# A change to a kernel

A Trainium2 kernel in raw Bass for eight cores. Each change is traced through the code before it is run; then its result is given, and at the end why.

## The inputs

From the reference program:

~~~python
D_MODEL = 1024
BATCH = 8
SEQ = 8192
DEPTH = 2
DEC_BATCH = 32
DEC_SEQ = 64
PAST_LEN = 4096
CHUNK = 64
MLP_CHUNK = 128
HEAD_DIM = 64
D_A = 512
N_HEADS_A = D_A // HEAD_DIM
D_B = 256
POOL_WINDOWS = (2, 4, 8, 16)
N_POOL_GROUPS = len(POOL_WINDOWS)
POOL_GROUP_DIM = D_B // N_POOL_GROUPS
POOL_STATE = max(POOL_WINDOWS) - 1
D_C = 256
N_HEADS_C = D_C // HEAD_DIM
CONV_W = 3
D_MIX = D_A + D_B + D_C
D_IN = 2 * D_A + D_B + 3 * D_C
D_FF = -(-8 * D_MODEL // (3 * 256)) * 256
ALPHA = (2 * DEPTH) ** 0.25
BETA = (8 * DEPTH) ** -0.25
LN_EPS = 1e-5
kernel_name = 'hybrid_stream_gmlp_pool_shortconv_step'
def setup_inputs(seed: int = 0) -> dict:
    key = jax.random.key(seed)
    ks = jax.random.split(key, 24)
    f32 = jnp.float32
    nrm = lambda k, shp, sc: jax.random.normal(k, shp, f32) * sc
    return {
        'x_prompt': nrm(ks[0], (BATCH, SEQ, D_MODEL), 1.0),
        'x_sample': nrm(ks[1], (DEC_BATCH, DEC_SEQ, D_MODEL), 1.0),
        'state_pool': nrm(ks[2], (DEPTH, DEC_BATCH, POOL_STATE, D_B), 1.0),
        'state_conv': nrm(ks[3], (DEPTH, DEC_BATCH, CONV_W - 1, D_C), 1.0),
        'ln_mix_g': 1.0 + nrm(ks[4], (DEPTH, D_MODEL), 0.02),
        'ln_mix_b': nrm(ks[5], (DEPTH, D_MODEL), 0.02),
        'w_in': nrm(ks[6], (DEPTH, D_MODEL, D_IN), D_MODEL ** -0.5),
        'v_norm_g': 1.0 + nrm(ks[7], (DEPTH, D_A), 0.02),
        'v_norm_b': nrm(ks[8], (DEPTH, D_A), 0.02),
        'w_spatial': nrm(ks[9], (DEPTH, N_HEADS_A, MLP_CHUNK, MLP_CHUNK), MLP_CHUNK ** -0.5),
        'b_spatial': 1.0 + nrm(ks[10], (DEPTH, N_HEADS_A, MLP_CHUNK), 0.02),
        'w_pool': nrm(ks[11], (DEPTH, N_POOL_GROUPS, POOL_GROUP_DIM, POOL_GROUP_DIM), POOL_GROUP_DIM ** -0.5),
        'pool_scale': 1.0 + nrm(ks[12], (DEPTH, D_B), 0.1),
        'conv_w': nrm(ks[13], (DEPTH, CONV_W, D_C), CONV_W ** -0.5),
        'w_out': nrm(ks[14], (DEPTH, D_MIX, D_MODEL), BETA * D_MIX ** -0.5),
        'ln_ffn_g': 1.0 + nrm(ks[15], (DEPTH, D_MODEL), 0.02),
        'ln_ffn_b': nrm(ks[16], (DEPTH, D_MODEL), 0.02),
        'w_gate': nrm(ks[17], (DEPTH, D_MODEL, D_FF), D_MODEL ** -0.5),
        'w_up': nrm(ks[18], (DEPTH, D_MODEL, D_FF), D_MODEL ** -0.5),
        'w_down': nrm(ks[19], (DEPTH, D_FF, D_MODEL), BETA * D_FF ** -0.5),
    }
~~~

## The kernel

This version passes the check below. Parts that the changes do not touch are left out, as marked.

~~~python
import bisect
import collections
import contextlib
import numpy as np
import concourse.bass as bass
import concourse.mybir as mybir
from concourse.bass_utils import run_bass_kernel_spmd
F32 = mybir.dt.float32
BF16 = mybir.dt.bfloat16
F16 = mybir.dt.float16
AF = mybir.ActivationFunctionType
ALU = mybir.AluOpType
D = 1024
DFF = 2816
NK = 8
NFC = 22
NFP = 11
ALPHA = float(4 ** 0.25)
EPS = 1e-5
NSLOT = 12
GFIRST = 4
NIN, NIO, NDNU = 16, 24, 42
# ... lines 23 to 28 left out
P_GM, P_BM, P_GF, P_BF, P_PS, P_CW, P_VG, P_VB = 0, 8, 16, 24, 32, 34, 40, 44
P_LAYER = 48
# ... lines 31 to 40 left out
class Sched:
# ... lines 42 to 48 left out
    def add(self, eng, fn, reads=(), writes=(), dma_chan=None):
        op = _Op(eng, fn, dma_chan is not None, dma_chan)
        op.idx = self.n
        self.n += 1
        deps = {}
        res = self.res
        def dep(o, raw):
            if (not o.is_dma) and (not op.is_dma) and o.eng == op.eng and op.eng == "pe":
                return
            deps[o.idx] = o
        for k in reads:
            st = res.get(k)
            if st is None:
                st = res[k] = [{}, {}]
            for o in st[0].values():
                dep(o, True)
        for k in writes:
            st = res.get(k)
            if st is None:
                st = res[k] = [{}, {}]
            for o in st[1].values():
                dep(o, False)
            for o in st[0].values():
                dep(o, False)
        tok = ("dma", dma_chan) if op.is_dma else eng
        for k in reads:
            res[k][1][tok] = op
        for k in writes:
            st = res[k]
            if st[1]:
                st[0] = {tok: op}
                st[1] = {}
            else:
                st[0][tok] = op
        op.deps = list(deps.values())
        if op.is_dma:
            c = self.chan_count.get(dma_chan, 0) + 1
            self.chan_count[dma_chan] = c
            op.sig = c
        self.ops[eng].append(op)
        return op
# ... lines 90 to 129 left out
    def emit(self, final_wait_eng="sp"):
# ... lines 131 to 144 left out
        with contextlib.ExitStack() as st:
            esem = {e: st.enter_context(nc.semaphore("s_" + e)) for e in self.ENGS}
# ... lines 147 to 174 left out
class Bg:
    def __init__(self):
        self.tasks = []
        self.credit = 0.0
        self.now = 0.0
    def add(self, task):
        self.tasks.append(task)
    def _step(self):
        task = self.tasks[0]
        kind, cost, fn = task.steps.pop(0)
        if kind != "p":
            fn()
        if not task.steps:
            self.tasks.pop(0)
    def advance(self, pe_us, dve_us, kinds="daA"):
        self.now += pe_us
        self.credit = max(min(self.credit + pe_us - dve_us, 2.0), -6.0)
        left = {k: 1 for k in kinds}
        while self.tasks:
            task = self.tasks[0]
            kind, cost, fn = task.steps[0]
            if kind == "p":
                if task.until is None:
                    task.until = self.now + cost
                if self.now < task.until:
                    return
                task.until = None
            elif kind != "x":
                if not left.get(kind):
                    return
                if kind == "d":
                    if self.credit <= 0:
                        return
                    self.credit -= cost
                left[kind] -= 1
            self._step()
    def finish(self, task):
        while task.steps:
            self._step()
class Task:
    def __init__(self, steps):
        self.steps = steps
        self.until = None
def build(npt):
    W = widths(npt)
# ... lines 220 to 222 left out
    def din(name, shape):
        return nc.dram_tensor(name, shape, F32, kind="ExternalInput").ap()
    def dout(name, shape):
        return nc.dram_tensor(name, shape, F32, kind="ExternalOutput").ap()
# ... lines 227 to 231 left out
    wiof = din("wiof", [2, NIO, 128, 1024])
    wsf = din("wsf", [2, 33, 2, 128, 1024])
    wst = din("wst", [2, 128, 8, 128])
    bsp = din("bsp", [2, 2, 4, 128])
    wpl = din("wpl", [2, 64, 4, 64])
    cst = din("cst", [128, 34])
    yp = dout("yp", [nt, 128, NK, 512])
    o_pool_p = dout("o_pool_p", [2, 128, 2, 15])
    o_pool_s = dout("o_pool_s", [2, 128, 2, 60])
    o_conv_p = dout("o_conv_p", [2, 128, 2, 2])
    o_conv_s = dout("o_conv_s", [2, 128, 2, 8])
    o_v = dout("o_v", [2, 256, 512])
    wio = nc.dram_tensor("wio", [2, NIO, 128, 1024], BF16).ap()
    wgu = nc.dram_tensor("wgu", [2, NFP, 7, 128, 1024], F16).ap()
    wdn = nc.dram_tensor("wdn", [2, 7, 6, 128, 2, 512], F16).ap()
    rs = nc.dram_tensor("rs", [2, 2, 128, NK, 512], F32).ap()
    mid = nc.dram_tensor("mid", [nt, 128, NK, 512], F32).ap()
# ... lines 249 to 252 left out
    yb = [sb("yA", [128, NK, 512], F32), sb("yB", [128, NK, 512], F32)]
# ... lines 254 to 256 left out
    stg = sb("stg", [128, 8, 512], F16)
    s5 = sb("s5", [128, 2, 512], F32)
    s11 = sb("s11", [128, 2, 512], F32)
    s12 = sb("s12", [128, 2, 512], F32)
# ... lines 261 to 266 left out
    wsP = sb("wsP", [128, 16, 128], BF16)
    bmP = sb("bmP", [128, 8, 128], F32)
    wpbd = sb("wpbd", [128, 4, 128], BF16)
    ones = sb("ones", [128, 128], BF16)
    cst_sb = sb("cst_sb", [128, 34], F32)
    pv = sb("pv", [128, 2 * P_LAYER], F32)
    av = sb("av", [128, 2 * P_LAYER], F32)
    a0 = sb("a0", [128, 2], F32)
    epst = sb("epst", [128, 1], F32)
    ptail = sb("ptail", [128, 2, 2, 15], F32)
    ctail = sb("ctail", [128, 2, 2, 2], F32)
    vst = sb("vst", [128, 4, 6], F32)
    vmv = sb("vmv", [128, 4, 2], F32)
    vrs = sb("vrs", [128, 4], F32)
# ... lines 281 to 287 stand in the diff
    def alloc(seed=0):
        assert banks
        for _ in range(len(banks)):
            b = banks.popleft()
            if width[b] >= seed:
                return b
            banks.append(b)
        b = banks.popleft()
        S.add("pe", lambda e: e.matmul(ps[:, b, :], lhsT=ones[:], rhs=wsP[:, 0:4, :].rearrange("p a b -> p (a b)"), start=True, stop=True),
              reads=["ones", ("wsP", 0)], writes=[PS(b)])
        wrote(b, 512)
        return b
    def release(b):
        assert b not in banks
        banks.append(b)
    def wrote(b, n):
        width[b] = n
    def PS(b):
        return ("ps", b)
    def hkeys(off, nbytes):
        return [("H", g) for g in range(off // 512, (off + nbytes - 1) // 512 + 1)]
    def hview(off, n, dt):
        size = 4 if dt == F32 else 2
        a = hid[:, off // 2:(off + n * size) // 2]
        return a if dt == F16 else a.bitcast(dt)
    class R:
# ... lines 314 to 319 left out
        def k(self, i):
            return hkeys(self.off + i * self.step, self.step)
        def all(self):
            return hkeys(self.off, self.nbytes)
# ... lines 324 to 326 left out
    def scratch(T, mixed=False):
# ... lines 328 to 336 left out
        c.parts = []
        for c0, n, nseg in ((0, 128, 1), (128, 256, 4)) if mixed else ((0, T, 1),):
# ... lines 339 to 360 left out
    def make_item(p, l):
        it = Item()
        it.p, it.l, it.seq, it.N = p, l, p + l * np_, W[p]
        it.par, N = it.seq % 2, W[p]
        it.tiles = []
# ... lines 366 to 374 left out
        it.x = lambda h, a, b: xtb[it.par][h][:, a:b, 0:N]
        it.XK = lambda h, a, b: [("xt", it.par, h, k) for k in range(a, b)]
        it.t = lambda w, a, b: tx[:, 4 * w + a:4 * w + b, 0:N]
        it.TK = lambda w, a, b: [("T", 4 * w + k) for k in range(a, b)]
        h5 = hid[:].rearrange("p (k s c) -> p k s c", k=NFP, s=5)
        it.h = lambda s, a, b: h5[:, a:b, s, 0:N]
        it.HK = lambda s, a, b: sum([hkeys(k * 5120 + s * 1024, 1024) for k in range(a, b)], [])
        it.yh = lambda h, d: yb[h][:, d, 0:N]
        it.YH = lambda h, d: [("y", h, d)]
# ... lines 384 to 389 left out
    for o in order:
        stg_, who, l = o[:3]
        if stg_ == "in":
            seq += [("io", l, u) for u in range(NIN)]
        elif stg_ == "out":
            seq += [("io", l, u) for u in range(NIN, NIO)]
        elif stg_ == "gu" and item(who, l).seq < PLAIN_GU:
            seq += [("pg", l, fp, q) for fp in range(o[3], o[4]) for q in range(4)]
        elif stg_ == "gu":
            seq += [("gu", l, fp, p) for fp in range(o[3], o[4]) for p in GU_ORDER]
        elif stg_ == "dn" and item(who, l).seq < PLAIN_DN:
            seq += [("pd", l, mh, kh, v) for mh in range(2) for kh, v in plain_order()]
        elif stg_ == "dn":
            seq += [("dn", l, u) for u in range(NDNU)]
# ... lines 404 to 433 stand in the diff
            else:
                at(n - 6, cast)
            return
        if kind == "io":
            u = seq[n][2]
            dst, src, keys = ring[:, s_, :], wio[l, u], [("wio", l, u)]
        elif kind == "gu":
            fp, p = seq[n][2:]
            dst, src, keys = ring[:, s_, :].bitcast(F16), wgu[l, fp, p], [("wg", l, fp, p)]
        elif kind == "pg":
# ... lines 444 to 446 left out
            S.add("pool", lambda e: e.dma_start(out=ring[:, s_, :].bitcast(F16).rearrange("p (c q) -> p c q", c=2), in_=src),
                  writes=[("ring", s_)], dma_chan=("wp", s_))
            return
        elif kind == "pd":
# ... lines 451 to 454 left out
            S.add("pool", lambda e: e.dma_start(out=ring[:, s_, 0:nc_ * 512].bitcast(F16).rearrange("p (c q) -> p c q", c=nc_), in_=src),
                  writes=[("ring", s_)], dma_chan=("wp", s_))
            return
        else:
# ... lines 459 to 463 left out
            keys = [("wd", l, p, c) for c in range(2 * v, 2 * v + nc_)]
        assert all(k in S.res for k in keys), seq[n]
        S.add("sp", lambda e: e.dma_start(out=dst, in_=src), reads=keys, writes=[("ring", s_)], dma_chan=("w", s_))
    plan = []
    def at(n, fn):
        st["at"] += 1
        bisect.insort(plan, (n, st["at"], fn))
# ... lines 471 to 478 left out
    def unit(kind, i=0):
        n = st["n"] + i
        assert n < st["ld"] and seq[n][0] == kind, (n, seq[n], kind)
        r = ring[:, n % NSLOT, :]
        return (r if kind == "io" else r.bitcast(F16)), ("ring", n % NSLOT)
    def pdma(fn, reads=(), writes=(), eng="sp"):
        st["pr"] += 1
        return S.add(eng, fn, reads=list(reads), writes=list(writes), dma_chan=("pr", st["pr"]))
    def bdma(fn, writes):
        S.add("act", fn, writes=writes, dma_chan="bsp")
    yev = {0: [], 1: []}
    for o in order:
        if o[0] == "out":
            yev[o[3]].append(("io", o[1], o[2]))
        elif o[0] == "dn":
            for h in range(2):
                yev[h].append(("dn", o[1], o[2]))
    def y_load(h, ev, d0, d1):
        kind, p, l = ev
        N, par = W[p], item(p, l).par
        if kind == "io":
            src, rd = (mid[2 * p + h], [("mid", 2 * p + h, d) for d in range(d0, d1)]) if l else (xp[2 * p + h], [])
        else:
            src, rd = rs[par, h], [("rs", par, h, d) for d in range(d0, d1)]
        S.add("sp", lambda e: e.dma_start(out=yb[h][:, d0:d1, 0:N], in_=src[:, d0:d1, 0:N]), reads=rd,
# ... lines 504 to 513 stand in the diff
        return yev[h][i + 1] if i + 1 < len(yev[h]) else None
    def load_xt(tl, l, seen=()):
        src = mid if l else xp
        for k in range(0, NK, 2):
            S.add("pool", lambda e, k=k: e.dma_start(out=tl.xt[:, k:k + 2, :].bitcast(BF16), in_=src[tl.t][:, k:k + 2, 0:tl.T]),
                  reads=[("mid", t, d) for t in ([tl.t] if l else []) + list(seen) for d in range(NK)], writes=tl.XT(k) + tl.XT(k + 1), dma_chan=("xt", tl.par, tl.h, k))
    wsTmp = tx[:, 0:4, :].rearrange("p a b -> p (a b)").bitcast(BF16).rearrange("p (h c) -> p h c", h=16)
    bmTmp = tx[:, 4:8, :].rearrange("p a b -> p (a b)").bitcast(F32).rearrange("p (h c) -> p h c", h=8)
    WST = [[("T", 0), ("T", 1)], [("T", 2), ("T", 3)]]
    BMT = [[("T", 4), ("T", 5)], [("T", 6), ("T", 7)]]
# ... lines 524 to 534 stand in the diff
    S.add("dve", lambda e: e.memset(a0[:, 1:2], 0.0), writes=["a0"])
    S.add("dve", lambda e: e.memset(ptail[:], 0.0), writes=["ptail0", "ptail1"])
    S.add("dve", lambda e: e.memset(ctail[:], 0.0), writes=["ctail0", "ctail1"])
    def first_x(tl, eng):
        for k in range(NK):
            S.add(eng, lambda e, k=k: e.tensor_copy(out=tl.xt[:, k, :].bitcast(BF16), in_=yb[tl.h][:, k, :]),
                  reads=[("y", tl.h, k)], writes=tl.XT(k))
    first_x(PI[0][0].tiles[0], "dve")
# ... lines 543 to 576 stand in the diff
            at(20 + 16 * h, lambda h=h: load_xt(PI[0][1].tiles[h], 0))
    def back(l, c, eng, p0, p1, src, keys, buf=0):
        if c < 22:
            fp, half = c // 2, c % 2
            dst = wgu[l, fp, p0:p1, :, half * 512:(half + 1) * 512].rearrange("c p q -> p c q")
# ... lines 582 to 586 left out
        S.add(eng, lambda e: e.dma_start(out=dst, in_=src), reads=sum(keys, []), writes=wk, dma_chan=("pw", eng, buf, p0))
    def prep(l, c, buf):
        A22, A21, A11, A12, Q2, Q3, Q1, Q4 = range(8)
        ap, K = ((stg, "stg"), (tx, "T"))[buf]
# ... lines 591 to 593 left out
        def add(o, x, y, op):
            S.add("pool", lambda e: e.tensor_tensor(out=ap[:, o, :], in0=ap[:, x, :], in1=ap[:, y, :], op=op),
                  reads=[(K, x), (K, y)], writes=[(K, o)])
        def wb(i, p0, p1):
            back(l, c, "pool", p0, p1, ap[:, i:i + p1 - p0, :], [[(K, q)] for q in range(i, i + p1 - p0)], buf)
# ... lines 599 to 623 left out
    steps = [f for c in range(33) for f in prep(1, c, 0)]
    for i, f in enumerate(steps):
        at(n0 + (n1 - n0) * i // len(steps), f)
    def fold_v_bias(l, var):
        BM = [("bm", l_, v, hh, i) for l_ in range(2) for v in range(2) for hh in range(2) for i in range(2)]
        w, wk = (wsTmp, WST[l] + [("wsTd", l_, g) for l_ in range(2) for g in range(2)]) if var else (wsP[:], [("wsP", l)])
        bm = bmTmp if var else bmP[:]
        for q in range(2):
# ... lines 632 to 636 left out
            for hq in range(4):
                h = 4 * q + hq
                j, hh = h // 2, h % 2
                pr = slice(hh * 64, (hh + 1) * 64)
# ... lines 641 to 649 left out
    def fold_pool(l, d):
        n = st["n"] + d
        s_ = n % NSLOT
# ... lines 653 to 668 left out
    lnt = {0: None, 1: None}
    def stats(tl, which, l, d, first, e2):
        T, s = tl.T, tl.slot
        _, ab, key = residual(which, l)
        y = tl.y(d)
        o2, k2 = (S2[:, s, 0:T], ("S2", s)) if first else (sq[:, d % 2, 0:T], ("sq", d % 2))
        S.add("act", lambda e: e.activation(out=o2, in_=y, func=AF.Square, bias=ab(d)), reads=tl.Y(d) + [key], writes=[k2])
        if first:
            S.add("dve", lambda e: e.tensor_scalar(out=S1[:, s, 0:T], in0=y, scalar1=ab(d), scalar2=None, op0=ALU.add),
                  reads=tl.Y(d) + [key], writes=[("S1", s)])
        else:
            S.add("dve", lambda e: e.scalar_tensor_tensor(out=S1[:, s, 0:T], in0=y, scalar=ab(d), in1=S1[:, s, 0:T], op0=ALU.add, op1=ALU.add),
                  reads=tl.Y(d) + [key, ("S1", s)], writes=[("S1", s)])
            S.add(e2, lambda e: e.tensor_tensor(out=S2[:, s, 0:T], in0=S2[:, s, 0:T], in1=o2, op=ALU.add), reads=[("S2", s), k2], writes=[("S2", s)])
    def ln_task(tl, which, l):
        T, s = tl.T, tl.slot
        _, ab, key = residual(which, l)
        g0 = l * P_LAYER + (P_GM if which == "mix" else P_GF)
        final = which == "ffn"
        bk = {}
        def high():
# ... lines 690 to 693 left out
        def total():
# ... lines 695 to 700 left out
        def mean():
            S.add("act", lambda e: e.activation(out=mu[:, 0:T], in_=ps[:, bk[0], 0:T], func=AF.Copy, scale=1.0 / D), reads=[PS(bk[0])], writes=["mu"])
            S.add("act", lambda e: e.activation(out=rsd[:, 0:T], in_=ps[:, bk[0], 0:T], func=AF.Square, scale=1.0 / D), reads=[PS(bk[0])], writes=["rsd"])
        def var():
            S.add("dve", lambda e: e.scalar_tensor_tensor(out=rsd[:, 0:T], in0=ps[:, bk[1], 0:T], scalar=1.0 / D, in1=rsd[:, 0:T],
                                                          op0=ALU.mult, op1=ALU.subtract), reads=[PS(bk[1]), "rsd"], writes=["rsd"])
# ... lines 707 to 711 left out
        def norm(d):
            y = tl.y(d)
            g = pv[:, g0 + d:g0 + d + 1]
            b_ = pv[:, g0 + 8 + d:g0 + 8 + d + 1]
            def f():
                S.add("dve", lambda e: e.scalar_tensor_tensor(out=y, in0=y, scalar=ab(d), in1=mu[:, 0:T], op0=ALU.add, op1=ALU.subtract),
                      reads=tl.Y(d) + [key, "mu"], writes=tl.Y(d))
                S.add("pool", lambda e: e.tensor_tensor(out=y, in0=y, in1=rsd[:, 0:T], op=ALU.mult), reads=tl.Y(d) + ["rsd"], writes=tl.Y(d))
            def h():
                if final:
                    S.add("act", lambda e: e.activation(out=y, in_=y, func=AF.Identity, scale=g, bias=b_), reads=tl.Y(d) + ["pv"], writes=tl.Y(d))
                else:
                    S.add("act", lambda e: e.activation(out=tl.xt[:, d, 0:T], in_=y, func=AF.Identity, scale=g, bias=b_),
                          reads=tl.Y(d) + ["pv"], writes=tl.XT(d))
# ... lines 726 to 732 stand in the diff
            fs = [norm(d)[i] for d in (2 * k, 2 * k + 1)]
            return lambda: [f() for f in fs]
        put_ = [("d", 1.5 * T / 512, two(k, 0)) for k in range(4)]
        act = [("a", 1.6, two(k, 1)) for k in range(4)]
        nop = ("x", 0.0, lambda: None)
        out, back = [nop] * 4, [nop] * 4
# ... lines 739 to 745 stand in the diff
                out[k] = ("x", 0.0, lambda d=d: y_keep(tl, d - 2, d + 2))
# ... lines 747 to 758 stand in the diff
            S.add("dve", lambda e: e.tensor_tensor(out=out, in0=a, in1=b, op=ALU.subtract), reads=ak + bk, writes=ok)
        for k in range(0, 4, 2):
            def f(k=k):
                op(it.t(0, k, k + 2), it.TK(0, k, k + 2), it.x(1, k, k + 2), it.XK(1, k, k + 2), it.x(0, k, k + 2), it.XK(0, k, k + 2))
                op(it.t(1, k, k + 2), it.TK(1, k, k + 2), it.x(1, 4 + k, 6 + k), it.XK(1, 4 + k, 6 + k), it.t(0, k, k + 2), it.TK(0, k, k + 2))
# ... lines 764 to 766 left out
            steps += [("d", 1.4 * it.N / 512, f), ("d", 1.4 * it.N / 512, g)]
        return Task(steps)
    def stage_in(tl, l):
        T, nch, mixed = tl.T, tl.T // 128, tl.mixed
        c_ = SCM if mixed else SCP[T]
        AE = eng2(tl.it, l, 2)
        pc = l * P_LAYER
        xt = (lambda k, a, b: tl.xt[:, k, a:b].bitcast(BF16))
        first_tile = tl.t == 0 and l == 0
        def own(q):
            if q.sample:
                return c_.ws.ap, c_.ws.all(), c_.bm.ap, c_.bm.all()
            return wsP[:, 8 * l:8 * l + 8, :], [("wsP", l)], bmP[:, 4 * l:4 * l + 4, :], [("bmat", l, 0)]
# ... lines 780 to 783 left out
        def seg(q, ap2d):
            return ap2d.rearrange("p (s q) -> p s q", s=q.nseg)
        def of(q, ap2d):
            return seg(q, ap2d[:, q.c0:q.c0 + q.n])
        def xb(q, j, a, n):
            return seg(q, q.xbuf.ap[:, j, 0:LP(q)])[:, :, a:a + n]
        def zb(q, j, a, n):
            return seg(q, q.zbuf.ap[:, j, 0:LC(q)])[:, :, a:a + n]
# ... lines 792 to 830 left out
        for c in range(nch):
# ... lines 832 to 834 left out
            if mixed and c:
# ... lines 836 to 838 left out
                S.add("dve", lambda e, z=z: e.tensor_tensor(out=z, in0=z, in1=c_.vrow.ap[:, 0, :], op=ALU.mult),
# ... lines 840 to 842 left out
                S.add("sp", lambda e, c=c, z=z: e.dma_start(out=o_v[l, (c - 1) * 128:c * 128, :], in_=z), reads=zk, dma_chan=("ov", c))
            release(b)
        for q in c_.parts:
            if q.sample:
                for j in range(2):
                    S.add("act", lambda e, q=q, j=j: e.copy(out=xb(q, j, 0, 15), in_=seg(q, c_.st1.ap[:, j, 0:60])), reads=c_.st1.all(), writes=q.xbuf.k(j))
                    S.add("act", lambda e, q=q, j=j: e.copy(out=zb(q, j, 0, 2), in_=seg(q, c_.st2.ap[:, j, 0:8])), reads=c_.st2.all(), writes=q.zbuf.k(j))
            else:
                S.add("act", lambda e, q=q: e.copy(out=q.xbuf.ap[:, :, 0:15], in_=ptail[:, l, :, :]), reads=["ptail%d" % l], writes=q.xbuf.all())
                S.add("act", lambda e, q=q: e.copy(out=q.zbuf.ap[:, :, 0:2], in_=ctail[:, l, :, :]), reads=["ctail%d" % l], writes=q.zbuf.all())
        def fm_group():
            w, wk = unit("io")
            b = alloc()
            for kc in range(NK):
                S.add("pe", lambda e, kc=kc, b=b, w=w: e.matmul(ps[:, b, 0:T], lhsT=w[:, kc * 128:(kc + 1) * 128],
                                                                rhs=xt(kc, 0, T), start=(kc == 0), stop=(kc == 7)),
                      reads=tl.XT(kc) + [wk], writes=[PS(b)])
            wrote(b, T)
# ... lines 861 to 887 stand in the diff
            return q.xbuf.ap[:, j, :], q.pscr.ap[:, 0, :], q.pscr.ap[:, 1, :], q.xbuf.k(j), q.pscr.k(0), q.pscr.k(1)
        def pool_sums(j):
            for q in c_.parts:
                X, A, B, XK, AK, BK = pool_views(q, j)
                n = LP(q)
                S.add(AE, lambda e, X=X, A=A, n=n: e.tensor_tensor(out=A[:, 1:n], in0=X[:, 1:n], in1=X[:, 0:n - 1], op=ALU.add), reads=XK, writes=AK)
                if j == 1:
                    S.add(AE, lambda e, A=A, B=B, n=n: e.tensor_tensor(out=B[:, 3:n], in0=A[:, 3:n], in1=A[:, 1:n - 2], op=ALU.add), reads=AK, writes=BK)
                    S.add(AE, lambda e, A=A, B=B, n=n: e.tensor_tensor(out=A[:, 7:n], in0=B[:, 7:n], in1=B[:, 3:n - 4], op=ALU.add), reads=BK, writes=AK)
        def pool_diff(j):
            for q in c_.parts:
# ... lines 899 to 902 left out
                S.add("dve", lambda e, A=A, B=B, n=n, o=o, w=w: e.scalar_tensor_tensor(out=B[:, o:n], in0=A[:, o - w:n - w], scalar=msk[:, j:j + 1], in1=A[:, o:n],
                                                                                       op0=ALU.mult, op1=ALU.add), reads=AK + ["cst"], writes=BK)
                df = c_.cat.ap[:, 4 + j, :]
                S.add("dve", lambda e, q=q, B=B, n=n, df=df: e.scalar_tensor_tensor(
                    out=of(q, df), in0=seg(q, B[:, 0:n])[:, :, 15:], scalar=rw[:, j:j + 1], in1=xb(q, j, 15, q.seglen),
                    op0=ALU.mult, op1=ALU.subtract), reads=BK + XK + ["cst"], writes=c_.cat.k(4 + j))
# ... lines 909 to 915 left out
        def gate_c(j):
            b = fm_group()
            for q in c_.parts:
                S.add("dve", lambda e, q=q: e.tensor_tensor(out=zb(q, j, 2, q.seglen), in0=zb(q, j, 2, q.seglen), in1=of(q, ps[:, b, :]), op=ALU.mult),
                      reads=[PS(b)] + q.zbuf.k(j), writes=q.zbuf.k(j))
            release(b)
            for q in c_.parts:
                S.add("act", lambda e, q=q: e.activation(out=of(q, c_.ybuf.ap[:, j, :]), in_=zb(q, j, 0, q.seglen), func=AF.Copy, scale=cw(0, j)),
                      reads=q.zbuf.k(j) + ["pv"], writes=c_.ybuf.k(j))
        def conv(j):
            for q in c_.parts:
                yv = of(q, c_.ybuf.ap[:, j, :])
                for k in (1, 2):
                    S.add("dve", lambda e, q=q, k=k, yv=yv: e.scalar_tensor_tensor(out=yv, in0=zb(q, j, k, q.seglen), scalar=cw(k, j), in1=yv, op0=ALU.mult, op1=ALU.add),
                          reads=q.zbuf.k(j) + c_.ybuf.k(j) + ["pv"], writes=c_.ybuf.k(j))
# ... lines 931 to 935 left out
        def spatial(j):
            bz = alloc()
            for q in c_.parts:
                ws, WS, _, _ = own(q)
                for c in range(q.c0 // 128, (q.c0 + q.n) // 128):
                    for hh in range(2):
                        h = 2 * j + hh
                        S.add("pe", lambda e, c=c, hh=hh, h=h, ws=ws: e.matmul(
                            ps[hh * 64:(hh + 1) * 64, bz, c * 128:(c + 1) * 128], lhsT=c_.vn.ap[:, c, h * 64:(h + 1) * 64], rhs=ws[:, h, :],
                            start=(c == 0), stop=(c == nch - 1), skip_group_check=True), reads=c_.vn.k(c) + WS, writes=[PS(bz)])
            wrote(bz, T)
            bu = fm_group()
            zs, zk = c_.zscr.ap[:, j % 2, 0:T], c_.zscr.k(j % 2)
            for q in c_.parts:
                _, _, bm, BM = own(q)
                n = q.n // 128
                cut = lambda a, q=q, n=n: a[:, q.c0:q.c0 + q.n].rearrange("p (c i) -> p c i", c=n)
                S.add("dve", lambda e, cut=cut, bm=bm, n=n: e.scalar_tensor_tensor(
                    out=cut(zs), in0=cut(ps[:, bz, :]), scalar=pv[:, pc + P_VG + j:pc + P_VG + j + 1],
                    in1=bm[:, j:j + 1, :].broadcast_to([128, n, 128]), op0=ALU.mult, op1=ALU.add), reads=[PS(bz), "pv"] + BM, writes=zk)
            release(bz)
            S.add("dve", lambda e: e.tensor_tensor(out=c_.cat.ap[:, j, 0:T], in0=zs, in1=ps[:, bu, 0:T], op=ALU.mult),
                  reads=[PS(bu)] + zk, writes=c_.cat.k(j))
            release(bu)
# ... lines 960 to 1009 stand in the diff
        return "pool" if l or it.p >= first else "dve"
    def first_acc(y, yk, b, n, ag, key):
        S.add("dve", lambda e: e.scalar_tensor_tensor(out=y, in0=y, scalar=ag, in1=ps[:, b, 0:n], op0=ALU.mult, op1=ALU.add),
              reads=[PS(b), key] + yk, writes=yk)
    def next_acc(y, yk, b, n):
        S.add("dve", lambda e: e.tensor_tensor(out=y, in0=y, in1=ps[:, b, 0:n], op=ALU.add), reads=[PS(b)] + yk, writes=yk)
    def stage_out(tl, l):
        T = tl.T
        c_ = SCM if tl.mixed else SCP[T]
        before_acc(tl.slot)
        ag, _, key = residual("mix", l)
        KO = (0, 4, 1, 6, 2, 5, 7, 3)
        e2 = "pool"
# ... lines 1023 to 1026 left out
        def mm(w, wk, b, i):
            k = KO[i]
            S.add("pe", lambda e: e.matmul(ps[:, b, 0:T], lhsT=w[:, k * 128:(k + 1) * 128], rhs=c_.cat.ap[:, k, 0:T], start=(i == 0), stop=(i == 7)),
                  reads=c_.cat.k(k) + [wk], writes=[PS(b)])
        for d in range(NK):
            if d < 2:
                if d == 0:
                    two_ = [unit("io", i) + (alloc(),) for i in range(2)]
# ... lines 1035 to 1039 left out
            else:
                w, wk = unit("io")
                b = alloc()
                if first and d + 1 < NK:
                    fold_pool(l, 1)
                for i in range(8):
                    mm(w, wk, b, i)
            wrote(b, T)
            done()
            if first and d == 1:
# ... lines 1050 to 1056 stand in the diff
        N = it.N
        eh = eng2(it, l)
        sc = N / 512
        plain = it.seq < PLAIN_GU
        if fp0 == 0:
            for tl in it.tiles:
                bg.finish(tl.task)
            if not plain:
                bg.finish(it.ttask)
        def plain_pair(fp):
            s_ = ((s11, "s11"), (s12, "s12"))
            for h in range(2):
                z, zk = s_[h]
                for part in range(2):
                    B = [alloc(), alloc()]
                    for kh in range(2):
                        w, wk = unit("pg", 0 if h else 2 * part + kh)
                        for i in range(2):
                            for k in range(4):
                                o = (k // 2) * 512 + (k % 2) * 256 + i * 128
                                S.add("pe", lambda e, w=w, b=B[i], k=k, o=o, kh=kh, h=h: e.matmul(
                                    ps[:, b, 0:N], lhsT=w[:, o:o + 128], rhs=it.x(h, 4 * kh + k, 4 * kh + k + 1)[:, 0, :],
# ... lines 1079 to 1160 left out
    def hsub(it, o, x, y, a, b, eng="dve"):
# ... lines 1162 to 1166 left out
    def stage_dn_plain(it, l):
        N = it.N
        for tl in it.tiles:
# ... lines 1170 to 1202 left out
        for tl in it.tiles:
            after_acc(tl, "ffn", l)
    def stage_dn(it, l, nxt):
        N = it.N
        sc = N / 512
        e2 = "pool"
        for tl in it.tiles:
# ... lines 1210 to 1220 left out
        for p, src in ((P1, 0), (P2, 2), (P6, 0), (P7, 1), (P4, 2), (P5, 4), (P3, 3)):
# ... lines 1222 to 1227 left out
            for m in range(4):
# ... lines 1229 to 1274 left out
                if e2 == "dve" and p in (P2, P4, P5, P3):
                    dve += 0.7
                yield 2.38 * sc, dve * sc, "" if p == P3 and m > 1 else "daA"
# ... lines 1278 to 1280 left out
    for o in order:
        stg_, p, l = o[:3]
        it = item(p, l)
        if stg_ == "in":
            g = stage_in(it.tiles[o[3]], l)
        elif stg_ == "out":
            g = stage_out(it.tiles[o[3]], l)
        elif stg_ == "gu":
            g = stage_gu(it, l, *o[3:])
        else:
            nxt = item(*o[3]) if o[3] is not None else None
# ... lines 1292 to 1297 stand in the diff
        S.emit(final_wait_eng="sp")
    return nc
def plain_order():
    out = []
# ... lines 1302 to 1309 left out
def stage_order(np_):
# ... lines 1311 to 1313 left out
    def io(x):
# ... lines 1315 to 1352 left out
    return cst
def _pack_io(w_in, w_out):
    out = np.empty((2, NIO, 128, 1024), np.float32)
    for l in range(2):
# ... lines 1357 to 1366 stand in the diff
        out[l, NIN:NIO] = wo.transpose(2, 1, 0, 3).reshape(8, 128, 1024)
    return out
def _pack_products(w_gate, w_up, w_down):
    out = np.empty((2, 33, 2, 128, 2, 512), np.float32)
    for l in range(2):
        for c in range(22):
            fp, half = c // 2, c % 2
            def blk(w, k0):
                v = w[l].reshape(8, 128, NFP, 2, 128)[k0 + 2 * half:k0 + 2 * half + 2, :, fp]
# ... lines 1376 to 1386 left out
def make_in_maps(inputs, n_cores, npt):
# ... lines 1388 to 1393 left out
        for at, a in ((P_GM, f["ln_mix_g"][l]), (P_BM, f["ln_mix_b"][l]), (P_GF, f["ln_ffn_g"][l]), (P_BF, f["ln_ffn_b"][l]),
                      (P_PS, f["pool_scale"][l]), (P_CW, f["conv_w"][l].reshape(-1)), (P_VG, f["v_norm_g"][l]), (P_VB, f["v_norm_b"][l])):
# ... lines 1396 to 1402 left out
    xp, xs, sp, sc = f["x_prompt"], f["x_sample"], f["state_pool"], f["state_conv"]
    maps = []
    W = widths(npt)
# ... lines 1406 to 1422 left out
def gather(results, n_cores, npt):
    W = widths(npt)
# ... lines 1425 to 1438 left out
~~~

## The check

Each version is built for the chip and then run in the instruction-level simulator with its race detector on. The run must end, and the outputs must be finite and agree with the reference within bounds. A version can fail by a data race, a semaphore race, a deadlock, NaN or inf, wrong values, a read of memory that it has not written, or a refusal by the build. The simulator fills memory that was never written with NaN and refuses most reads of bytes that still belong to an earlier tile. The race detector takes semaphore waits and drains, with what follows from them, as order. Queue order serves between TensorE's matmuls and transposes, except in the row-tile case below; on another engine it does not order a compute instruction's write after an earlier compute instruction's read, whatever the distance. It also counts as data races, when nothing orders them, two engines on one PSUM bank and 32-partition quadrant, reads included; two matmuls from different row tiles of one tiling mode into one bank and quadrant; and two Pool instructions in which different Q7 cores both read or both write the same 16 partitions, the cores being counted from each operand's start partition. A wait on an engine's compute instruction covers its earlier compute instructions. Most reads of SBUF or PSUM bytes last written under another tensor's name are refused, padding included.

## Change 1, to the kernel above

~~~diff
--- before.py
+++ after.py
@@ -281,7 +281,7 @@
     vnm = sb("vnm", [128, 4], F32)
     ps = nc.alloc_psum_tensor("ps", [128, 8, 512], F32)
     S = Sched(nc)
-    bg = Bg()
+    bg, bg2 = Bg(), Bg()
     st = {"n": 0, "ld": 0, "pr": 0, "at": 0}
     banks = collections.deque(range(8))
     width = [0] * 8
@@ -404,30 +404,35 @@
     when = [0.0]
     for x in seq:
         when.append(when[-1] + {"io": 1.85, "pg": 3.46, "pd": 3.46}.get(x[0], 1.73))
-    STG32 = [(hview(4096 * i, 1024, F32), hkeys(4096 * i, 4096)) for i in range(4)]
+    STG32 = [(hview(4096 * i, 1024, F32), hkeys(4096 * i, 4096)) for i in range(5)]
     STG32.append((tx[:, 8:12, :].rearrange("p a b -> p (a b)").bitcast(F32), [("T", i) for i in range(8, 12)]))
+    STG32 += [(b[:].rearrange("p a b -> p (a b)"), [(k, 0), (k, 1)]) for b, k in ((s5, "s5"), (s11, "s11"), (s12, "s12"))]
+    STG32 += [(stg[:, 4 * i:4 * i + 4, :].rearrange("p a b -> p (a b)").bitcast(F32), [("stg", 4 * i + q) for q in range(4)]) for i in range(2)]
+    NST = len(STG32)
     def emit_stage32(n):
         if n >= NIO:
             return
-        ap, keys = STG32[n % 5]
-        S.add("sp", lambda e: e.dma_start(out=ap, in_=wiof[0, n]), writes=keys, dma_chan=("s32", n % 5))
+        ap, keys = STG32[n % NST]
+        S.add("sp", lambda e: e.dma_start(out=ap, in_=wiof[0, n]), writes=keys, dma_chan=("s32", n % NST))
     def write_io(l, u, s_):
         S.add("sp", lambda e: e.dma_start(out=wio[l, u], in_=ring[:, s_, :]), reads=[("ring", s_)], writes=[("wio", l, u)],
-              dma_chan=("w0", u % 6))
+              dma_chan=("w0", u % NSLOT))
     def emit_load(n):
         kind, l = seq[n][:2]
         s_ = n % NSLOT
         if n < NIO:
             assert seq[n] == ("io", 0, n)
-            ap, keys = STG32[n % 5]
+            ap, keys = STG32[n % NST]
             eng = ("act", "dve", "act", "dve", "pool", "pool", "dve", "pool", "pool", "dve", "pool", "pool")[n] if n < NSLOT else "pool" if n % 3 else "act"
             def cast():
                 if eng == "act":
                     S.add("act", lambda e: e.copy(out=ring[:, s_, :], in_=ap), reads=keys, writes=[("ring", s_)])
                 else:
                     S.add(eng, lambda e: e.tensor_copy(out=ring[:, s_, :], in_=ap), reads=keys, writes=[("ring", s_)])
-                emit_stage32(n + 5)
-                if n < NIN:
+                emit_stage32(n + NST)
+                if n < NSLOT:
+                    at(n + 3, lambda: write_io(0, n, s_))
+                elif n < NIN:
                     write_io(0, n, s_)
             if n < NSLOT:
                 cast()
@@ -504,10 +509,10 @@
               writes=[("y", h, d) for d in range(d0, d1)], dma_chan=("yl", h, d0))
     def y_save(tl, d0, d1):
         par, h = tl.par, tl.h
-        S.add("sp", lambda e: e.dma_start(out=rs[par, h, :, d0:d1, 0:tl.T], in_=yb[h][:, d0:d1, 0:tl.T]),
+        S.add("pool", lambda e: e.dma_start(out=rs[par, h, :, d0:d1, 0:tl.T], in_=yb[h][:, d0:d1, 0:tl.T]),
               reads=[("y", h, d) for d in range(d0, d1)], writes=[("rs", par, h, d) for d in range(d0, d1)], dma_chan=("ysv", par, h, d0))
     def y_keep(tl, d0, d1):
-        S.add("sp", lambda e: e.dma_start(out=mid[tl.t, :, d0:d1, 0:tl.T], in_=yb[tl.h][:, d0:d1, 0:tl.T]),
+        S.add("act", lambda e: e.dma_start(out=mid[tl.t, :, d0:d1, 0:tl.T], in_=yb[tl.h][:, d0:d1, 0:tl.T]),
               reads=[("y", tl.h, d) for d in range(d0, d1)], writes=[("mid", tl.t, d) for d in range(d0, d1)], dma_chan=("yk", tl.it.p % 4, tl.h, d0))
     def y_next(h, ev):
         i = yev[h].index(ev)
@@ -524,11 +529,15 @@
     for n in range(4):
         y_load(0, ("io", 0, 0), 2 * n, 2 * n + 2)
         emit_stage32(n)
-    emit_stage32(4)
+    for n in range(4, NST):
+        emit_stage32(n)
+    S.add("pool", lambda e: e.dma_start(out=wsP[:, 0:8, :], in_=wst[0]), writes=[("wsP", 0)], dma_chan=("ws", 0, 0))
+    S.add("dve", lambda e: e.memset(wpbd[:], 0.0), writes=["wpbd"])
+    for gg in range(2):
+        S.add("pool", lambda e, gg=gg: e.dma_start(out=wpbd[gg * 64:(gg + 1) * 64, :, gg * 64:(gg + 1) * 64], in_=wpl[gg]),
+              reads=["wpbd"], writes=[("wpbdd", gg)], dma_chan=("wp", gg))
     pdma(lambda e: e.dma_start(out=pv[:], in_=pvec), writes=["pv"], eng="act")
     pdma(lambda e: e.dma_start(out=cst_sb[:], in_=cst), writes=["cst"], eng="act")
-    S.add("dve", lambda e: e.memset(wsTmp, 0.0), writes=WST[0] + WST[1])
-    S.add("dve", lambda e: e.memset(wpbd[:], 0.0), writes=["wpbd"])
     S.add("dve", lambda e: e.memset(ones[:], 1.0), writes=["ones"])
     S.add("dve", lambda e: e.memset(epst[:], EPS), writes=["eps"])
     S.add("dve", lambda e: e.memset(a0[:, 0:1], ALPHA), writes=["a0"])
@@ -543,34 +552,40 @@
     for n in range(NSLOT):
         emit_load(n)
     st["ld"] = NSLOT
-    for l in range(2):
-        S.add("pool", lambda e, l=l: e.dma_start(out=wsP[:, 8 * l:8 * l + 8, :], in_=wst[l]), writes=[("wsP", l)], dma_chan=("ws", l, 0))
-    for gg in range(2):
-        S.add("pool", lambda e, gg=gg: e.dma_start(out=wpbd[gg * 64:(gg + 1) * 64, :, gg * 64:(gg + 1) * 64], in_=wpl[gg]),
-              reads=["wpbd"], writes=[("wpbdd", gg)], dma_chan=("wp", gg))
-    for l in range(2):
-        for i in range(2):
-            S.add("dve", lambda e, l=l, i=i: e.tensor_scalar(out=wpbd[:, 2 * l + i, :], in0=wpbd[:, 2 * l + i, :],
-                                                             scalar1=pv[:, l * P_LAYER + P_PS + i:l * P_LAYER + P_PS + i + 1], scalar2=None, op0=ALU.mult),
-                  reads=["pv", "wpbd", ("wpbdd", 0), ("wpbdd", 1)], writes=[("wpsc", l)])
-    for l in range(2):
-        for gg in range(2):
-            S.add("pool", lambda e, l=l, gg=gg: e.dma_start(
-                out=wsTmp[gg * 64:(gg + 1) * 64, 8 * l:8 * l + 8, gg * 64:(gg + 1) * 64], in_=wst[l, 0:64, :, 0:64]),
-                reads=WST[l], writes=[("wsTd", l, gg)], dma_chan="wsT")
-    for l in range(2):
+    def early():
+        for l in range(2):
+            for i in range(2):
+                S.add("dve", lambda e, l=l, i=i: e.tensor_scalar(out=wpbd[:, 2 * l + i, :], in0=wpbd[:, 2 * l + i, :],
+                                                                 scalar1=pv[:, l * P_LAYER + P_PS + i:l * P_LAYER + P_PS + i + 1], scalar2=None, op0=ALU.mult),
+                      reads=["pv", "wpbd", ("wpbdd", 0), ("wpbdd", 1)], writes=[("wpsc", l)])
+        S.add("dve", lambda e: e.tensor_scalar(out=av[:], in0=pv[:], scalar1=ALPHA, scalar2=None, op0=ALU.mult), reads=["pv"], writes=["av"])
+    def bias_rows(l):
         for hh in range(2):
             pr = slice(hh * 64, (hh + 1) * 64)
-            bdma(lambda e, l=l, hh=hh, pr=pr: e.dma_start(
+            bdma(lambda e, hh=hh, pr=pr: e.dma_start(
                 out=bmP[pr, 4 * l:4 * l + 4, :], in_=bsp[l, hh].unsqueeze(0).broadcast_to([64, 4, 128])), writes=[("bm", l, 0, hh, 0)])
-            for half in range(2):
-                bdma(lambda e, l=l, hh=hh, pr=pr, half=half: e.dma_start(
-                    out=bmTmp[pr, 4 * l:4 * l + 4, half * 64:(half + 1) * 64],
-                    in_=bsp[l, hh][:, 0:64].unsqueeze(0).broadcast_to([64, 4, 64])), writes=[("bm", l, 1, hh, half)])
-    S.add("dve", lambda e: e.tensor_scalar(out=av[:], in0=pv[:], scalar1=ALPHA, scalar2=None, op0=ALU.mult), reads=["pv"], writes=["av"])
-    for l in range(2):
-        S.add("dve", lambda e, l=l: e.memset(wsP[64:128, 8 * l:8 * l + 8, 0:64], 0.0), writes=[("wsP", l)])
-    at(6, lambda: y_load(1, ("io", 0, 0), 0, 8))
+    def late():
+        bias_rows(1)
+        S.add("pool", lambda e: e.dma_start(out=wsP[:, 8:16, :], in_=wst[1]), writes=[("wsP", 1)], dma_chan=("ws", 1, 0))
+        S.add("dve", lambda e: e.memset(wsP[64:128, 8:16, 0:64], 0.0), writes=[("wsP", 1)])
+        S.add("dve", lambda e: e.memset(wsTmp, 0.0), writes=WST[0] + WST[1])
+        for l in range(2):
+            for gg in range(2):
+                S.add("pool", lambda e, l=l, gg=gg: e.dma_start(
+                    out=wsTmp[gg * 64:(gg + 1) * 64, 8 * l:8 * l + 8, gg * 64:(gg + 1) * 64], in_=wst[l, 0:64, :, 0:64]),
+                    reads=WST[l], writes=[("wsTd", l, gg)], dma_chan="wsT")
+            for hh in range(2):
+                pr = slice(hh * 64, (hh + 1) * 64)
+                for half in range(2):
+                    bdma(lambda e, l=l, hh=hh, pr=pr, half=half: e.dma_start(
+                        out=bmTmp[pr, 4 * l:4 * l + 4, half * 64:(half + 1) * 64],
+                        in_=bsp[l, hh][:, 0:64].unsqueeze(0).broadcast_to([64, 4, 64])), writes=[("bm", l, 1, hh, half)])
+    bias_rows(0)
+    S.add("dve", lambda e: e.memset(wsP[64:128, 0:8, 0:64], 0.0), writes=[("wsP", 0)])
+    at(10, early)
+    at(NIO + 4, late)
+    for k in range(4):
+        at(12 + 2 * k, lambda k=k: y_load(1, ("io", 0, 0), 2 * k, 2 * k + 2))
     at(18, lambda: first_x(PI[0][0].tiles[1], "pool"))
     if np_ > 1:
         for h in range(2):
@@ -726,7 +741,7 @@
             return f, h
         def put(d0):
             def f():
-                S.add("sp", lambda e: e.dma_start(out=yp[tl.t, :, d0:d0 + 2, 0:T], in_=yb[tl.h][:, d0:d0 + 2, 0:T]),
+                S.add("act", lambda e: e.dma_start(out=yp[tl.t, :, d0:d0 + 2, 0:T], in_=yb[tl.h][:, d0:d0 + 2, 0:T]),
                       reads=tl.Y(d0) + tl.Y(d0 + 1), dma_chan=("y", tl.h, d0))
             return f
         def two(k, i):
@@ -739,7 +754,8 @@
         for k in range(4):
             d = 2 * k
             if not final:
-                out[k] = ("x", 0.0, lambda d=d: y_save(tl, d, d + 2))
+                if k % 2:
+                    out[k] = ("x", 0.0, lambda d=d: y_save(tl, d - 2, d + 2))
             elif l:
                 out[k] = ("x", 0.0, put(d))
             elif k % 2:
@@ -747,12 +763,14 @@
             nx = y_next(tl.h, ("dn" if final else "io", tl.it.p, l))
             if nx:
                 back[k] = ("x", 0.0, lambda d=d: y_load(tl.h, nx, d, d + 2))
-        steps = [("p", 2.0, None), ("a", 1.2, high), ("p", 4.5, None), ("x", 0.0, total), ("p", 1.2, None),
+        last = [] if final else [("a", 0.7, lambda: stats(tl, which, l, NK - 1, False, "pool"))]
+        steps = last + [("p", 2.0, None), ("a", 1.2, high), ("p", 4.5, None), ("x", 0.0, total), ("p", 1.2, None),
                  ("a", 1.2, mean), ("d", 0.7, var), ("A", 2.6, root),
                  put_[0], put_[1], act[0], out[0], put_[2], act[1], out[1], put_[3], act[2], out[2], act[3], out[3]]
-        for k in range(4):
-            steps += [("p", 4.0 if k == 0 else 2.5, None), back[k]]
-        return Task(steps)
+        task = Task(steps)
+        task.after = Task(sum([[("p", 4.0 if k == 0 else 2.5, None), back[k]] for k in range(4)], []))
+        steps.append(("x", 0.0, lambda: bg2.add(task.after)))
+        return task
     def t_task(it):
         steps = []
         def op(out, ok, a, ak, b, bk):
@@ -861,27 +879,36 @@
             done()
             return b
         dt = 1.73 * T / 512
-        for j in range(2):
+        def pool_in(j):
             b = fm_group()
             for q in c_.parts:
-                S.add("act", lambda e, q=q, j=j, b=b: e.copy(out=xb(q, j, 15, q.seglen), in_=of(q, ps[:, b, :])), reads=[PS(b)], writes=q.xbuf.k(j))
+                S.add("act", lambda e, q=q: e.copy(out=xb(q, j, 15, q.seglen), in_=of(q, ps[:, b, :])), reads=[PS(b)], writes=q.xbuf.k(j))
             release(b)
-            yield dt, 0.0
-        for q in c_.parts:
-            if q.sample:
-                for j in range(2):
-                    S.add("act", lambda e, q=q, j=j: e.copy(out=seg(q, c_.so1.ap[:, j, 0:60]), in_=xb(q, j, q.seglen, 15)), reads=q.xbuf.k(j), writes=c_.so1.k(j))
-                S.add("sp", lambda e: e.dma_start(out=o_pool_s[l], in_=c_.so1.ap[:, :, 0:60]), reads=c_.so1.all(), dma_chan="so1")
-            else:
-                S.add("act", lambda e, q=q: e.copy(out=ptail[:, l, :, :], in_=q.xbuf.ap[:, :, q.n:q.n + 15]), reads=q.xbuf.all(), writes=["ptail%d" % l])
-                if mixed:
-                    S.add("sp", lambda e: e.dma_start(out=o_pool_p[l], in_=ptail[:, l, :, :]), reads=["ptail%d" % l], dma_chan="so3")
-        for j in range(2):
+        def conv_in(j):
             b = fm_group()
             for q in c_.parts:
-                S.add("act", lambda e, q=q, j=j, b=b: e.copy(out=zb(q, j, 2, q.seglen), in_=of(q, ps[:, b, :])), reads=[PS(b)], writes=q.zbuf.k(j))
+                S.add("act", lambda e, q=q: e.copy(out=zb(q, j, 2, q.seglen), in_=of(q, ps[:, b, :])), reads=[PS(b)], writes=q.zbuf.k(j))
             release(b)
-            yield dt, 0.0
+        def pool_tail():
+            for q in c_.parts:
+                if q.sample:
+                    for j in range(2):
+                        S.add("act", lambda e, q=q, j=j: e.copy(out=seg(q, c_.so1.ap[:, j, 0:60]), in_=xb(q, j, q.seglen, 15)), reads=q.xbuf.k(j), writes=c_.so1.k(j))
+                    S.add("sp", lambda e: e.dma_start(out=o_pool_s[l], in_=c_.so1.ap[:, :, 0:60]), reads=c_.so1.all(), dma_chan="so1")
+                else:
+                    S.add("act", lambda e, q=q: e.copy(out=ptail[:, l, :, :], in_=q.xbuf.ap[:, :, q.n:q.n + 15]), reads=q.xbuf.all(), writes=["ptail%d" % l])
+                    if mixed:
+                        S.add("sp", lambda e: e.dma_start(out=o_pool_p[l], in_=ptail[:, l, :, :]), reads=["ptail%d" % l], dma_chan="so3")
+        def conv_tail():
+            for q in c_.parts:
+                if q.sample:
+                    for j in range(2):
+                        S.add("act", lambda e, q=q, j=j: e.copy(out=seg(q, c_.so2.ap[:, j, 0:8]), in_=zb(q, j, q.seglen, 2)), reads=q.zbuf.k(j), writes=c_.so2.k(j))
+                    S.add("sp", lambda e: e.dma_start(out=o_conv_s[l], in_=c_.so2.ap[:, :, 0:8]), reads=c_.so2.all(), dma_chan="so2")
+                else:
+                    S.add("act", lambda e, q=q: e.copy(out=ctail[:, l, :, :], in_=q.zbuf.ap[:, :, q.n:q.n + 2]), reads=q.zbuf.all(), writes=["ctail%d" % l])
+                    if mixed:
+                        S.add("sp", lambda e: e.dma_start(out=o_conv_p[l], in_=ctail[:, l, :, :]), reads=["ctail%d" % l], dma_chan="so4")
         rw = cst_sb[:, 0:2]
         msk = cst_sb[:, 2:4]
         def pool_views(q, j):
@@ -960,50 +987,51 @@
         zt = 2.1 * T / 512
         dv = T / 512 * (1.3 if mixed else 1.0)
         ps_ = 0.0 if AE == "pool" else 0.75 * dv
-        pool_sums(0)
+        conv_in(0)
+        yield dt, 0.0
+        gate_c(0)
+        conv(0)
+        yield dt, 2.2 * dv
+        conv_in(1)
+        yield dt, 0.0
+        gate_c(1)
+        conv(1)
+        conv_tail()
+        yield dt, 2.2 * dv
         if first_tile:
             fold_v_bias(0, 0)
-        gate_c(0)
-        yield dt, 0.7 + ps_
         spatial(0)
-        conv(0)
+        yield zt, 1.45 * dv
+        pool_in(0)
+        pool_sums(0)
+        yield dt, ps_
+        spatial(1)
         pool_diff(0)
+        yield zt, 3.0 * dv
+        pool_in(1)
+        pool_tail()
         pool_sums(1)
-        yield zt, 4.6 * dv + 3 * ps_
-        gate_c(1)
-        for q in c_.parts:
-            if q.sample:
-                for j in range(2):
-                    S.add("act", lambda e, q=q, j=j: e.copy(out=seg(q, c_.so2.ap[:, j, 0:8]), in_=zb(q, j, q.seglen, 2)), reads=q.zbuf.k(j), writes=c_.so2.k(j))
-                S.add("sp", lambda e: e.dma_start(out=o_conv_s[l], in_=c_.so2.ap[:, :, 0:8]), reads=c_.so2.all(), dma_chan="so2")
-            else:
-                S.add("act", lambda e, q=q: e.copy(out=ctail[:, l, :, :], in_=q.zbuf.ap[:, :, q.n:q.n + 2]), reads=q.zbuf.all(), writes=["ctail%d" % l])
-                if mixed:
-                    S.add("sp", lambda e: e.dma_start(out=o_conv_p[l], in_=ctail[:, l, :, :]), reads=["ctail%d" % l], dma_chan="so4")
-        yield dt, 0.7
-        spatial(1)
-        conv(1)
-        yield zt, 3.0 * dv
+        yield dt, 3 * ps_
+        spatial(2)
+        yield zt, 1.45 * dv
         gate_b(0)
-        yield dt, 0.7
-        spatial(2)
         pool_diff(1)
-        yield zt, 3.0 * dv
+        yield dt, 2.2 * dv
         gate_b(1)
         yield dt, 0.7
         spatial(3)
         yield zt, 1.45 * dv
-        if tl.t == 1 and l == 0:
+        if tl.t == 2 and l == 0:
             fold_v_bias(1, 0)
             fold_v_bias(0, 1)
             fold_v_bias(1, 1)
     def before_acc(s):
         if lnt[s] is not None:
             bg.finish(lnt[s])
+            bg2.finish(lnt[s].after)
     def after_acc(tl, which, l):
         s = tl.slot
-        if lnt[s] is not None:
-            bg.finish(lnt[s])
+        before_acc(s)
         tl.task = lnt[s] = ln_task(tl, which, l)
         bg.add(tl.task)
     def eng2(it, l, first=1):
@@ -1050,7 +1078,8 @@
                 fold_pool(l, 0)
             first_acc(tl.y(d), tl.Y(d), b, T, ag(d), key)
             release(b)
-            stats(tl, "mix", l, d, d == 0, e2)
+            if d + 1 < NK:
+                stats(tl, "mix", l, d, d == 0, e2)
             yield 1.73 * T / 512, 1.55 * T / 512, "" if d > 5 else "daA"
         after_acc(tl, "mix", l)
     def stage_gu(it, l, fp0, fp1):
@@ -1292,6 +1321,7 @@
             g = stage_dn_plain(it, l) if it.seq < PLAIN_DN else stage_dn(it, l, nxt)
         for place in g:
             bg.advance(*place)
+            bg2.advance(place[0], 0.0, "")
     while bg.tasks:
         bg.finish(bg.tasks[0])
     with nc.allow_non_contiguous_dma(reason="small parameter and state transfers"):
@@ -1357,10 +1387,7 @@
         wi = w_in[l].reshape(8, 128, 2048)
         for u in range(4):
             out[l, u] = wi[2 * u:2 * u + 2, :, 512:1024].transpose(1, 0, 2).reshape(128, 1024)
-        cols = [1024, 1152, 1792, 1920]
-        for c0 in (1536, 1280):
-            for j in range(2):
-                cols += [c0 + 128 * j, 256 * (c0 == 1280) + 128 * j]
+        cols = [1792, 1536, 1920, 1664, 0, 1024, 128, 1152, 256, 1280, 1408, 384]
         for i, c0 in enumerate(cols):
             out[l, 4 + i] = wi[:, :, c0:c0 + 128].transpose(1, 0, 2).reshape(128, 1024)
         wo = w_out[l].reshape(8, 128, 8, 128)
~~~

### Trace

1. Hunks in order.
   - `bg2`: a second background queue.
   - `STG32` grows from 5 entries to 11: five `hid` blocks, `tx` 8:12, `s5`, `s11`, `s12`, two halves of `stg`. `write_io` uses channel `u % NSLOT`, and is put off to `n + 3` for n < 12.
   - `y_save` moves to the pool queue; `y_keep` moves to act.
   - The prelude stages 11 blocks; the `wsP` layer 0 and `wpbd` loads come first.
   - `early` at 10 and `late` at 28; `y_load(1, ...)` is split over 12, 14, 16, 18.
   - `put` moves to act.
   - Mix saves go in fours; the last mix `stats` moves into the task; `back` moves to `task.after` on `bg2`.
   - `stage_in` is reordered; the fold of the other biases moves from `tl.t == 1` to `tl.t == 2`; `before_acc` also finishes `after`.
   - `cols` is repacked.

2. Staging sizes. Five blocks end at byte 20480 of `hid`; the `h5` view gives 11*5*512*2 = 56320 bytes. `s5` holds 2*512 fp32 = 1024. Four `stg` rows are 4*512*2 = 4096 bytes = 1024 fp32. The list has 5+1+3+2 = 11 entries, so `NST` is 11. All shapes match `wiof[0, n]`.

3. Staging order. Blocks 0 to 10 go out in the prelude. Cast 0 emits stage 11 into entry 0 after reading it, and cast 11 uses it. Cast 11 emits stage 22 and cast 12 (at 6) emits stage 23; casts 22 and 23 come at 16 and 17. Every stage precedes its cast, and a reused entry waits for the earlier cast through its keys. On channel ("s32", n % 11) the second DMA follows the cast that waited for the first, so increments do not mix.

4. Can the first tile's scratch overwrite a staged block before its cast? Entry 4 (bytes 16384 to 20479) holds stage 15 until the cast at 9, while `stage_in` runs. The scratch layout is left out. By the printed shapes, `cat`, `vn`, `xbuf`, `zbuf`, `ybuf`, `zscr` and `pscr` may need roughly 34 KiB if the narrow buffers are 2-byte and the others fp32. The space above 20480 is 35840 bytes. Fitting is plausible, not proved. `stg` is staged until casts 20 and 21 at 14 and 15; the layer 0 product steps' start is left out also.

5. Ring write-back. Unit n < 12 is written out at n + 3; slot n % 12 is recast by load n + 12 at n + 6. The write is emitted first and the cast waits on it. Channel u % 12: u = 0 and u = 12 share one, but write 12 waits for cast 12, which waited for write 0. For the second tile, load 24 needs ("wio", 0, 0), recorded at 3; load 35 comes near n = 23 and unit 11 was written at 14. The `assert all(k in S.res ...)` holds there.

6. Early weights. `wpbd` is memset, then loaded (reads "wpbd"), then scaled in `early` on "dve" after both ("wpbdd", gg). Its user appears to be `fold_pool`, in `stage_out` at n >= 16. `av` is also written at 10, and `stage_out` is the first place in sight that may use it. Channel ("wp", 0) is shared with plain loads into ring slot 0; such a load waits for PE readers of that slot, emitted long after the scaling. The body of `fold_pool` is left out, but n = 10 precedes it.

7. The "bsp" channel. At n = 8 `fold_v_bias(0, 0)` runs with two DMAs issued, so its wait is 32. Ten more DMAs are issued in `late`. Could their increments fill that 32? The DMA page of the Trainium skill warns that two DMAs in flight on one semaphore can pass a wait early. `BM` lists every ("bm", l_, v, hh, i), all layers and variants. An op reading `BM` is therefore recorded as a reader of keys not yet written, and each later `bdma` writes such a key and waits for it through `for o in st[1].values()`. The consuming lines of the fold are left out, but `BM` has no other visible purpose. Later folds read all keys and wait for all twelve.

8. `late` at 28. `wsP` 8:16 is loaded and then memset on dve under ("wsP", 1), a tracked write after write. `wsTmp` is memset and the four DMAs read `WST[l]`. The `bmTmp` DMAs name only "bm" keys, not ("T", 4..7). Does anything touch `tx` 0:8 before the folds at the end of tile 2's `stage_in`? Staging holds only 8:12. `prep(0, c, 1)` would use T0 to T7; its start is left out, and so is `stage_order`. If it started before tile 2 the folds would read overwritten rows. Nothing printed shows that.

9. First reads of layer 1's `wsP` and bias rows: `own` for l = 1 and `fold_v_bias(1, 0)`. The latter is at tile 2, after the loads at 28, if two tiles of 24 units precede it. `alloc`'s filler reads only `wsP[:, 0:4, :]`, under ("wsP", 0).

10. `y_load(1, ...)` k = 3 is at 18, as is `first_x`. `bisect.insort` orders by (n, counter), and the load was registered first. The channels ("yl", 1, 0/2/4/6) match later loads.

11. Saves. k = 1 saves 0:4 and k = 3 saves 4:8. At `out[1]`, `put_[0]` and `put_[1]` have run; at `out[3]` all four have. The `rs` keys cover d0 to d1, so a load by pairs waits. `y_keep` and `put` on act still wait for the producing act and pool instructions: `dep` skips only PE pairs that are not DMAs. Reuse of a channel follows a `y_load` that waited for the earlier read.

12. Last statistics. `stage_out` stops at d = 6, and the mix task opens with `stats(..., NK - 1, False, "pool")` before `high`. The `ffn` task has `last = []`, and its own stage is unchanged. Count: eight terms, d = 0 with `first`. `y` 7 cannot be replaced earlier, since its `y_load` is in `after`.

13. `bg2`. The task's last step calls `bg2.add(task.after)`. `before_acc` finishes the task, then `after`; if that is already empty, the loop does nothing. With kinds "" the queue still takes "p" and "x", which is all it holds. Loads left at the end would be for `nx` = None, hence nops. The head lines of `stage_dn` and `stage_dn_plain` are left out; `stage_out` calls `before_acc`, and `after_acc` now does too. If the dn stages use it, each load precedes its accumulation.

14. `cols` against consumption. New order: conv_in 0 (1792), gate_c 0 (1536), conv_in 1 (1920), gate_c 1 (1664), spatial 0 (0), pool_in 0 (1024), spatial 1 (128), pool_in 1 (1152), spatial 2 (256), gate_b 0 (1280), gate_b 1 (1408), spatial 3 (384). The list is the same, twelve entries.

15. Data flow in the new order. `conv(0)` follows `gate_c(0)`. `conv_tail` follows both products, as before. `pool_diff(0)` reads `pscr` before `pool_sums(1)` rewrites it. `pool_tail` follows both `pool_in` copies, and `xbuf` is not altered by the sums. `pool_diff(1)` precedes `stage_out`. Each main buffer was live beside the others in the old order too, so aliasing among them is unlikely; `so1` is now written later, and its placement is left out.

16. Engines. Pool gets DMAs and SBUF operands only; PSUM is read by act and dve. Every dependency points to an earlier emitted op, so no cycle of waits arises.

17. Weighing. No printed line yields a fault. The riskiest new access is the late "bsp" traffic beside the wait for 32, closed by `BM` naming all keys. Among the unseen risks are the `tx` lifetime up to tile 2 and entry 4 of `hid`. The forecast is a pass.

Verdict before the run: it passes the check (chance of passing: 66 in 100).

### Result

The version passed the check. It also gave the right result on a Trainium2 chip.

## Why change 1 passed

A near version failed with a semaphore race:

~~~text
SemaphoreRace: SP (I-41655) increments semaphore 153:c48 from 16 to 32 and is not ordered after Pool (I-37942)'s wait for it >= 16, which can be met by SP (I-41648) (incremented it to 16) and also by this update: on hardware the wait may pass after either.
~~~

From that version to this one:

~~~diff
--- before.py
+++ after.py
@@ -417,5 +417,5 @@
     def write_io(l, u, s_):
         S.add("sp", lambda e: e.dma_start(out=wio[l, u], in_=ring[:, s_, :]), reads=[("ring", s_)], writes=[("wio", l, u)],
-              dma_chan=("w0", u % 6))
+              dma_chan=("w0", u % NSLOT))
     def emit_load(n):
         kind, l = seq[n][:2]
@@ -431,6 +431,8 @@
                     S.add(eng, lambda e: e.tensor_copy(out=ring[:, s_, :], in_=ap), reads=keys, writes=[("ring", s_)])
                 emit_stage32(n + NST)
-                if n < NIN:
+                if n < NSLOT:
                     at(n + 3, lambda: write_io(0, n, s_))
+                elif n < NIN:
+                    write_io(0, n, s_)
             if n < NSLOT:
                 cast()
~~~

The place most easily broken is the reuse of write-back semaphores. `write_io(0, n, s_)` for `n < NSLOT` now waits until `n + 3`, while the recast of that ring slot, load `n + 12`, comes at `n + 6`. The cast waits on the write's channel.

With `u % 6`, as in the near version, units 1 and 7 share a channel. Write 1 is emitted at 4, the Pool cast of unit 13 at 7, write 7 at 10. Write 7 depends on cast 7, not on write 1 or on cast 13, so its increment can also meet the `>= 16` wait. Units 2, 8 and 14 form the same pattern, and so, by the printed lines, do 4, 10 and 16 and 5, 11 and 17, since the casts of units 16 and 17, at 10 and 11, are on Pool too. The message names only "c48", and the lines that number the channels are left out, so the print does not tell which of these four pairs it met. The second hunk of the repair moves only writes 12 to 15 and leaves the pairs 4 and 10, and 5 and 11, as they are; the modulus is what parts them.

`u % NSLOT` leaves units 0 to 11 a channel each. Of the units that `cast` writes back, only 12 to 15 reuse one, and write 13 reads `("ring", s_)` after cast 13, which waited for write 1.

The starting kernel also had `u % 6`, but there write 7 was emitted in the prelude, before cast 13. Why the wait was not ambiguous there is not traced here; the lines that form waits are left out.

The deciding rule is the message's: a wait must not be able to pass on another unordered increment. The DMA page of the Trainium skill gives the same warning for two DMAs in flight on one semaphore.

The trace in hindsight. Step 5 decided it: "write 12 waits for cast 12, which waited for write 0" is the ordering that the near version lacked between units six apart, though the step does not ask what the old modulus would have done. Step 7 closes another shared channel, "bsp", with a right count: two DMAs, then ten, twelve in all.

Steps 4, 8, 9 and 13 leaned on left-out lines (scratch layout, `stage_order`, the `prep` start, the dn heads), and step 15 on likelihood for `so1`. The pass and the chip result show that none of these doubts failed in the runs made.

To carry over. When DMA writes on a shared semaphore channel are put off past the point where an earlier one is waited for, check that each later write on that channel is ordered after that wait or after the writes that it counts, or give each write in flight its own channel.
